# A change to a kernel

A Trainium2 kernel in raw Bass. Each change is traced through the code before it is run; then its result is given, and at the end why.

## The inputs

From the reference program:

~~~python
D_MODEL = 1024
BATCH = 1
SEQ = 2048
DEPTH = 2
CTX_LEN = 256
GRID_W = 64
EPS = 1e-6
N_DIR = 2
W_BRANCH = D_MODEL // 4
D_MIX = 4 * W_BRANCH
ML_HEADS = 4
ML_DH = W_BRANCH // ML_HEADS
ML_CHUNK = 128
DA_HEADS = 4
DA_V = W_BRANCH // DA_HEADS
DA_QK = DA_V // 2
Q_BLOCK = 128
ROPE_BASE = 10000.0
ROPE_AXIS = DA_QK // 2
SSM_HEADS = 4
SSM_P = W_BRANCH // SSM_HEADS
SSM_D_INNER = SSM_HEADS * SSM_P
SSM_GROUPS = 2
SSM_N = 128
SSM_CONV = 3
SSM_CHUNK = 128
SSM_XBC = SSM_D_INNER + 2 * SSM_GROUPS * SSM_N
HG_HEADS = 4
HG_DK = W_BRANCH // HG_HEADS
HG_DV = W_BRANCH // HG_HEADS
HG_CHUNK = 16
D_IN = sum(n for _, n in SEGMENTS)
kernel_name = "hybrid_mlstm_diffattn_ssd_hgrn2_prefix_dit"
F32 = jnp.float32
~~~

The reference program's inputs, by name, type and shape:

~~~text
x: float32 [1, 2048, 1024]
c: float32 [1, 1024]
ctx: float32 [1, 256, 1024]
c_ctx: float32 [1024]
w_mod: float32 [2, 1024, 3072]
b_mod: float32 [2, 3072]
norm_g: float32 [2, 1024]
w_in: float32 [2, 1024, 4632]
w_out: float32 [2, 1024, 1024]
ml_gate_b: float32 [2, 2, 2, 4]
ml_norm_g: float32 [2, 256]
da_lambda: float32 [2, 4, 32]
da_norm_g: float32 [2, 64]
ss_conv_w: float32 [2, 3, 768]
ss_conv_b: float32 [2, 768]
ss_dt_bias: float32 [2, 2, 4]
ss_a_log: float32 [2, 2, 4]
ss_d: float32 [2, 4]
ss_norm_g: float32 [2, 256]
hg_lower: float32 [2, 2, 256]
hg_norm_g: float32 [2, 256]
final_g: float32 [1024]
~~~

## The kernel

This version passes the check below. Parts that the changes do not touch are left out, as marked.

~~~python
from contextlib import ExitStack
import math
import numpy as np
import concourse.bass as bass
from concourse import mybir
F32 = mybir.dt.float32
BF16 = mybir.dt.bfloat16
ALU = mybir.AluOpType
ACT = mybir.ActivationFunctionType
AX = mybir.AxisListType
P = 128
D = 1024
SEQ = 2048
CTX = 256
DEPTH = 2
KT = D // P
CT = CTX // P
NT = (SEQ + CTX) // P
# ... lines 19 to 110 left out
class Kernel:
    def __init__(self, nc, ins, out, preset=()):
        self.preset = preset; self.nc, self.x, self.out, self.tag = nc, ins, out, "all"
        a = {name: nc.dram_tensor(name, shape, F32, kind="ExternalInput" if name in preset else "Internal").ap()
# ... lines 115 to 117 left out
        self.qa, self.qb = [nc.dram_tensor(name, (NT, P, 2 * H * P), BF16, kind="Internal").ap() for name in ("qa", "qb")]
# ... lines 119 to 129 left out
def modulation(k):
    nc = k.nc
    with ExitStack() as c:
        w = [k.sb(c, f"wm{b}", [P, KT, 512]) for b in range(2)]
        cc = k.sb(c, "cc", [P, 2, KT])
        t0 = k.sb(c, "t0", [P, 2, KT])
# ... lines 136 to 141 left out
        s = k.sems(c, "w_in0 w_in1 w_free small_in mod_mm mod_out act_step dve_step stores_done sigma_e sc_ready lb_e lb_l turns")
        with nc.Block() as block:
            @block.sync
            def _(sp):
# ... lines 146 to 154 left out
                for l in range(DEPTH):
                    wl = k.x["w_mod"][l].rearrange("(k p) n -> p k n", p=P)
                    with sp.Fori(0, 3) as i:
                        for b in range(2):
                            hold(sp, s["w_free"], i * 2 + (l * 6 + b + 1), s["turns"])
                            sp.dma_start(w[b][:], wl[:, :, bass.ds((i * 2 + b) * 512, 512)]).then_inc(s[f"w_in{b}"], 16)
# ... lines 161 to 172 left out
            def _(act):
                act.preload_act_table_set(TABLES)
                act.wait_ge(s["small_in"], 16 * 8)
                nc.scalar.activation(t0[:], cc[:], ACT.Exp, scale=-1.0).then_inc(s["sigma_e"], 1)
# ... lines 177 to 181 left out
            def _(dve):
# ... lines 183 to 188 left out
                st.then(nc.vector.tensor_scalar(t0[:], t0[:], 1.0, None, ALU.add))
                st.then(nc.vector.reciprocal(t0[:], t0[:]))
                nc.vector.tensor_tensor(sc[:].rearrange("p k a -> p a k"), cc[:], t0[:], ALU.mult).then_inc(s["sc_ready"], 1)
# ... lines 192 to 198 left out
                for l in range(DEPTH):
                    with dve.Fori(0, 3) as i:
                        for b in range(2):
# ... lines 202 to 204 left out
                            o = k.mod[:, l, bass.ds(m0, 4), :]
                            nc.vector.tensor_tensor(o, ps[b][:, 0:8].rearrange("p (m a) -> p m a", a=2),
                                                    bm[:, l, bass.ds(m0, 4)].unsqueeze(2).to_broadcast([P, 4, 2]),
# ... lines 208 to 224 left out
def hold(sp, sem, value, turns):
    sp.wait_ge(sem, value)
    sp.sem_inc(turns, 1)
def layer_input(k, l):
    if l == 0:
        return (k.x["ctx"][0].rearrange("(t p) n -> t p n", p=P), k.x["x"][0].rearrange("(t p) n -> t p n", p=P))
    return k.stream[0:CT], k.stream[CT:NT]
def projection(k, l):
# ... lines 233 to 239 left out
    order = sorted(gated)
    with ExitStack() as c:
# ... lines 242 to 255 left out
        s = k.sems(c, "w_in x_free small_in g_ready xn_ready xT_mm hT_ready block_mm act_step dve_step "
                      "exp_done e_free copied gated_done lf_neg lf_log lf_key kk_ready lf_neg2 lf_log2 lf_done "
                      + " ".join(f"bank_free{b}" for b in range(RING)) + " " + " ".join(f"st{n}" for n in range(10))
                      + " st_row0 st_row1 st_dt st_kk turns")
        own = list(s.values())
        s.update(k.queue_sems)
        def rounds(eng):
            for kind, first, n in ((1, 0, 1), (0, 1, (NT - CT) // 2)):
                with eng.Fori(0, n) as i:
                    yield i + first, kind, i * 2
        with nc.Block() as block:
            @block.gpsimd
            def _(gp):
# ... lines 269 to 271 left out
                for r, kind, i in rounds(gp):
                    for b in range(2):
                        gp.wait_ge(s["x_free"], r * 2 + (b + 1))
                        gp.dma_start(xt[b][:], (xc_ if kind else xl)[i + b]).then_inc(s[f"x_in{b}"], 16)
            @block.sync
            def _(sp):
# ... lines 278 to 287 left out
                for r, kind, i in rounds(sp):
                    for b in range(2):
                        t = r * 2 + b
                        for n, (c0, w) in enumerate(BLOCKS):
                            if plain[n] and n != 8:
                                hold(sp, s["copied"], r * 18 + (b * 9 + sum(bool(plain[m]) for m in range(n + 1))), s["turns"])
                            if n in gated:
                                hold(sp, s["gated_done"], r * 10 + (b * 5 + order.index(n) + 1), s["turns"])
                            if n == 8:
                                hold(sp, s["lf_done"], r * 2 + (b + 1), s["turns"])
                                hold(sp, s["kk_ready"], r * 2 + (b + 1), s["turns"])
# ... lines 299 to 313 left out
            def _(pe):
# ... lines 315 to 332 left out
                for r, kind, i in rounds(pe):
# ... lines 334 to 344 left out
            def _(act):
# ... lines 346 to 349 left out
                for r, kind, i in rounds(act):
# ... lines 351 to 402 left out
            def _(dve):
# ... lines 404 to 409 left out
                def modulate(r, b, kind):
                    dve.wait_ge(s["xT_mm"], r * 2 + (b + 1))
                    dve.sem_inc(s["x_free"], 1)
                    for q in range(KT):
                        ins = nc.vector.tensor_scalar(hT[b][:, q], ps[5 + q // 4][:, (q % 4) * P:(q % 4 + 1) * P],
                                                      G[:, q, kind:kind + 1], k.mod[:, l, q, kind:kind + 1],
                                                      ALU.mult, ALU.add)
                    ins.then_inc(s["hT_ready"], 1)
                for r, kind, i in rounds(dve):
                    modulate(r, 0, kind)
                    for b in range(2):
                        for n in range(10):
                            c0, w = BLOCKS[n]
                            if n == 5 and b == 0:
                                modulate(r, 1, kind)
# ... lines 425 to 468 left out
        self.place, self.per = {}, {}
# ... lines 470 to 492 left out
def gates(k, l):
    nc = k.nc
    with ExitStack() as c:
# ... lines 496 to 500 left out
        t0 = k.sb(c, "t0", [P, NT, 16])
# ... lines 502 to 509 left out
        R = k.sb(c, "R", [H, 2, 2, NT, P])
# ... lines 511 to 516 left out
        s = k.sems(c, "loaded raw_done e_done gate_done row_mm row_copied m_done mt_mm mt_copied end_mm end_copied "
                      "sum_mm arg_ready out_ready stored dve_step act_step gp_ready a_ready")
        col = lambda n: GT[:, :, GC[n]:GC[n] + 8]
        jobs = [(kind, d, q) for kind in range(2) for d in range(2) for q in range((NT + 3) // 4)]
        with nc.Block() as block:
            @block.sync
            def _(sp):
# ... lines 524 to 533 left out
                for d in range(2):
                    sp.dma_start(k.gr[:, 0, 4 * d:4 * d + 4].rearrange("t h p -> h t p"), NM[:, d]).then_inc(s["stored"], 16)
                    sp.dma_start(k.gr[:, 1, 4 * d:4 * d + 4].rearrange("t h p -> h t p"), R[:, 0, d]).then_inc(s["stored"], 16)
                sp.wait_ge(s["out_ready"], 1)
                sp.dma_start(k.gt.rearrange("t p n -> p t n"), GT[:]).then_inc(s["stored"], 16)
                sp.wait_ge(s["stored"], 16 * 5)
# ... lines 540 to 543 left out
            def _(dve):
# ... lines 545 to 547 left out
                for d in range(2):
                    h = slice(4 * d, 4 * d + 4)
                    V.tensor_tensor(li[:, :, h], gi[:, :, h], gb[:, d, 0].unsqueeze(1).to_broadcast([P, NT, H]), ALU.add)
                    V.tensor_tensor(t0[:, :, h], gi[:, :, 8 + 4 * d:12 + 4 * d],
                                    gb[:, d, 1].unsqueeze(1).to_broadcast([P, NT, H]), ALU.add)
                st.then(V.tensor_tensor(t0[:, :, 8:16], gd[:], dtb[:].unsqueeze(1).to_broadcast([P, NT, 8]), ALU.add))
                V.scalar_tensor_tensor(t1[:], t0[:], -1.0, t0[:], ALU.mult, ALU.min).then_inc(s["raw_done"], 1)
                dve.wait_ge(s["e_done"], 1)
                st.then(V.scalar_tensor_tensor(col("lf"), t0[:, :, 0:8], 0.0, t2[:], ALU.min, ALU.subtract))
# ... lines 557 to 562 left out
                st.then(V.scalar_tensor_tensor(col("dt"), t0[:, :, 8:16], 0.0, t2[:], ALU.max, ALU.add))
# ... lines 564 to 568 left out
                st.then(V.tensor_tensor_scan(f(M[:, 1, 0:CT])[:, ::-1], f(R[:, 1, 1, 0:CT])[:, ::-1],
                                             f(R[:, 0, 1, 0:CT])[:, ::-1], 0.0, ALU.add, ALU.max))
                st.then(V.tensor_tensor_scan(f(M[:, 1, CT:NT])[:, ::-1], f(R[:, 1, 1, CT:NT])[:, ::-1],
                                             f(R[:, 0, 1, CT:NT])[:, ::-1], M[:, 1, 0, 0:1], ALU.add, ALU.max))
# ... lines 573 to 579 left out
                st.then(V.tensor_copy(ms[:, CT:NT - 1, 4:8], me[:, CT + 1:NT, 4:8]))
# ... lines 581 to 595 left out
                V.tensor_tensor(col("ws"), col("ws"), col("dt"), ALU.mult).then_inc(s["out_ready"], 1)
            @block.scalar
            def _(act):
# ... lines 599 to 607 left out
                for n, (kind, d, q) in enumerate(jobs):
                    act.wait_ge(s["row_mm"], n + 1)
                    w = min(4, NT - 4 * q) * P
                    A(R[:, kind, d, 4 * q:4 * q + w // P].rearrange("h t p -> h (t p)"), ps[n % 4][0:H, 0:w], ACT.Copy) \
# ... lines 612 to 630 left out
            def _(pe):
# ... lines 632 to 634 left out
                for n, (kind, d, q) in enumerate(jobs):
                    if n >= 4:
                        pe.wait_ge(s["row_copied"], n - 3)
                    src = GT[:, :, GC["lf"]:GC["lf"] + 8] if kind else li[:]
# ... lines 639 to 661 left out
def tile_rounds(eng, backward):
    for first, n, base in ((0, 1, 0), (CT, (NT - CT) // 2, CT)):
        with eng.Fori(0, n) as i:
            for b in range(2):
                number = i * 2 + (first + b)
                yield number, (i * -2 + (base + 2 * n - 1 - b) if backward else number), b
# ... lines 668 to 740 left out
def states(k, l):
    nc = k.nc
    NLOAD = 9
    with ExitStack() as c:
# ... lines 745 to 755 left out
        S = [k.sb(c, f"S{b}", [P, STW]) for b in range(2)]
# ... lines 757 to 759 left out
        s = k.sems(c, "consts_in memsets zero_rows in0 in1 tile_done dve_step conv_gp conv_sum conv_exp conv_done "
                      "st_exp st_weighted st_stored0 st_stored1 xc_stored turns new_state act_step pe_step")
# ... lines 762 to 764 left out
        with nc.Block() as block:
            @block.sync
            def _(sp):
# ... lines 768 to 774 left out
                for slot, row in () if "xbc" in k.preset else ((1, 0), (CT, P + 1), (CT + 1, 0), (NT, P + 1)):
                    sp.dma_start(k.xbc[slot, row:row + 1], zero[:]).then_inc(s["zero_rows"], 16)
                sp.wait_ge(s["zero_rows"], 64) if "xbc" not in k.preset else None
                for n, t, b in tile_rounds(sp, True):
                    hold(sp, s["tile_done"], n * ENG + ENG, s["turns"])
# ... lines 780 to 868 left out
def mixing(k, l):
# ... lines 870 to 877 left out
    with ExitStack() as c:
# ... lines 879 to 887 left out
        S = two("S", [P, STW])
# ... lines 889 to 925 left out
        s = k.sems(c, "consts_in memsets in0 in1 tile_done dve_step act_step gp_step turns st_exp st_weighted "
# ... lines 927 to 938 left out
        with nc.Block() as block:
            @block.sync
            def _(sp):
# ... lines 942 to 945 left out
                for n, t, b in tile_rounds(sp, False):
                    hold(sp, s["tile_done"], n * ENG + ENG, s["turns"])
# ... lines 948 to 1294 left out
QG = 4
# ... lines 1296 to 1298 left out
def attention_keys(k, l, c, KA, KB, va):
    nc = k.nc
    ENG = 3
    with ExitStack() as c2:
# ... lines 1303 to 1315 left out
        s = k.sems(c2, "memsets in0 in1 v_in tile_done dve_step rotated high rest_ready mid low turn_mm qa_ready "
                       "k_copied qa_stored qb_stored turns act_step")
        NLOAD = 2
        with nc.Block() as block:
            @block.sync
            def _(sp):
# ... lines 1322 to 1326 left out
                for n, t, b in tile_rounds(sp, False):
                    hold(sp, s["tile_done"], n * ENG + ENG, s["turns"])
# ... lines 1329 to 1333 left out
            def _(gp):
                gp.memset(va[:, :, :, DH:DH + 1], 1.0)
                gp.memset(sQB[:, :, 2:4], 0.0)
                gp.memset(sKB[:, :, 2:4], 0.0).then_inc(s["turns"], 1)
                gp.wait_ge(s["turns"], 1)
                gp.memset(sKB[:, :, 2, 0:3], 1.0).then_inc(s["memsets"], 1)
            @block.vector
            def _(dve):
# ... lines 1342 to 1345 left out
                for n, t, b in tile_rounds(dve, False):
# ... lines 1347 to 1364 left out
                    for a, dst in ((0, KA), (1, KB)):
                        dve.wait_ge(s["turn_mm"], n * 3 + (a + 1))
                        V.tensor_copy(dst[:, :, bass.ds(t * P, P)],
# ... lines 1368 to 1373 left out
            def _(act):
                act.preload_act_table_set(TABLES)
                A = nc.scalar.activation
                act.sem_inc(s["qa_stored"], 16)
                act.sem_inc(s["qb_stored"], 16)
                act.wait_ge(s["memsets"], 1)
                for n, t, b in tile_rounds(act, False):
                    act.wait_ge(s["tile_done"], n * ENG + 2 * ENG)
                    act.wait_ge(s["rotated"], n + 1)
                    act.wait_ge(s["qb_stored"], n * 16 + 16)
                    rf = rot[:].rearrange("p a h x f -> p a h (x f)")
                    twice = lambda a: a.unsqueeze(2).to_broadcast([P, HM, 2, DQ])
                    A(sQA[:, :, 0:2], twice(rf[:, 0]), ACT.Copy)
                    A(sQA[:, :, 3], rf[:, 0], ACT.Copy)
                    A(sKA[:, :, 0:4:2], twice(rf[:, 1]), ACT.Copy)
                    A(sKB[:, :, 0], rf[:, 1], ACT.Copy).then_inc(s["high"], 1)
                    act.wait_ge(s["rest_ready"], n + 1)
                    A(sQA[:, :, 2], r1[:, 0], ACT.Copy)
                    A(sQB[:, :, 1], r1[:, 0], ACT.Copy)
                    A(sKA[:, :, 1], r1[:, 1], ACT.Copy)
                    A(sKB[:, :, 1], r1[:, 1], ACT.Copy).then_inc(s["mid"], 1)
                    act.wait_ge(s["low"], n + 1)
                    act.dma_start(k.qb[t], sQB[:].rearrange("p h a n -> p (h a n)")).then_inc(s["qb_stored"], 16)
                    act.wait_ge(s["turn_mm"], n * 3 + 3)
                    act.wait_ge(s["qa_stored"], n * 16 + 16)
                    A(oQA[:], k.bank[2][:].bitcast(BF16), ACT.Copy).then_inc(s["qa_ready"], 1)
                    act.wait_ge(s["qa_ready"], n + 1)
                    act.dma_start(k.qa[t], oQA[:]).then_inc(s["qa_stored"], 16)
                    act.sem_inc(s["tile_done"], 1)
                act.wait_ge(s["qa_stored"], 16 * (NT + 1))
                act.wait_ge(s["qb_stored"], 16 * (NT + 1))
            @block.tensor
            def _(pe):
                for n, t, b in tile_rounds(pe, False):
                    pe.wait_ge(s["tile_done"], n * ENG + 2 * ENG)
                    pe.wait_ge(s["low"], n + 1)
                    for a, src in enumerate((sKA, sKB, sQA)):
                        for h in range(HM):
                            ins = nc.tensor.transpose(k.bank[a][:].bitcast(BF16)[:, h * P:(h + 1) * P],
                                                      src[:, h].rearrange("p a n -> p (a n)"), idb[:])
                        ins.then_inc(s["turn_mm"], 1)
                    pe.wait_ge(s["turn_mm"], n * 3 + 3)
                    pe.sem_inc(s["tile_done"], 1)
        k.clear(s.values())
def attention(k, l):
    nc = k.nc
    lam_init = 0.8 - 0.6 * math.exp(-0.3 * l)
    scale = DQ ** -0.5
    with ExitStack() as c:
        KA = k.sb(c, "KA", [P, HM, NT * P], BF16)
        KB = k.sb(c, "KB", [P, HM, NT * P], BF16)
        va = k.sb(c, "va", [P, NT, H, DH + 1])
        attention_keys(k, l, c, KA, KB, va)
        k.tag += "m"
        two = lambda name, shape, dt=F32: [k.sb(c, f"{name}{b}", shape, dt) for b in range(2)]
        QA = two("QA", [P, QG, HM * P], BF16)
        QB = two("QB", [P, QG, HM * P], BF16)
        QT = two("QT", [P, QG * P], BF16)
        PT = [k.sb(c, f"PT{b}", [P, QG * P]) for b in range(3)]
        mxp = two("mxp", [P, QG, 3])
        mneg = two("mneg", [P, QG])
        mr = two("mr", [P, QG])
        rd = k.sb(c, "rd", [P, QG])
        om = two("om", [P, QG, DH])
        o = k.sb(c, "o", [P, QG, 256])
        sq = k.sb(c, "sq", [P, QG, 256])
        z = two("z", [P, QG, 256])
        ssq = k.sb(c, "ssq", [P, QG * H])
        gr = k.sb(c, "gr", [P, DH])
        lv = k.sb(c, "lv", [P, 4, DQ])
        lm = k.sb(c, "lm", [P, 4])
        eps = k.sb(c, "eps", [P, 1])
        idb = k.sb(c, "idb", [P, P], BF16)
        s = k.sems(c, "consts_in memsets in0 in1 dve_step act_step turns lam_dot lam_exp mx_mm mx_read qb_ready qt_mm "
                      "qt_copied st_mm exp_done pv_mm pv_read gp_step ssq_ready rstd_ready out_ready stored group_done ready")
        LAT = (QG, list(range(NT)), [(0, 1024), (1024, 2048), (2048, NT * P)])
        CTXG = (CT, list(range(CT)), [(0, CTX)])
        per = lambda shape: {"mx": HM * shape[0] * len(shape[2]), "hm": HM, "kt": HM * len(shape[1]), "one": 1}
        base = per(CTXG) if l == 0 else {"mx": 0, "hm": 0, "kt": 0, "one": 0}
        zero = {"mx": 0, "hm": 0, "kt": 0, "one": 0}
# ... lines 1454 to 1464 stand in the diff
                for out_, in_ in ((gr[:], k.x["da_norm_g"][l].unsqueeze(0).to_broadcast([P, DH])),
                                  (lv[:].rearrange("p a n -> p (a n)"),
                                   k.x["da_lambda"][l].rearrange("a n -> (a n)").unsqueeze(0).to_broadcast([P, 4 * DQ]))):
                    sp.dma_start(out_, in_).then_inc(s["consts_in"], 16)
                sp.sem_inc(s["group_done"], 2)
                for (nq, kts, units), cnt, b, r, t0, g in groups(sp):
                    hold(sp, s["group_done"], g + 1, s["turns"])
                    ts = bass.ds(t0, nq)
                    sp.dma_start(QA[b][:, 0:nq], k.qa[ts].rearrange("t p n -> p t n")).then_inc(s[f"in{b}"], 16)
# ... lines 1474 to 1482 stand in the diff
                st = Steps(gp, s["gp_step"])
                gp.memset(eps[:], EPS).then_inc(s["memsets"], 1)
                gp.wait_ge(s["ready"], 1)
                for (nq, kts, units), cnt, b, r, t0, g in groups(gp):
                    of = lambda a: a[:, 0:nq].rearrange("p q (h w) -> p (q h) w", h=H)
                    gp.wait_ge(s[f"in{b}"], r * (16 * NLOAD) + 16 * NLOAD)
                    st.then(V.tensor_tensor(of(z[b]), of(z[b]), gr[:].unsqueeze(1).to_broadcast([P, nq * H, DH]),
                                            ALU.mult))
                    gp.wait_ge(s["rstd_ready"], cnt("one", 1))
                    st.then(V.tensor_tensor(of(o), of(o), ssq[:, 0:nq * H].unsqueeze(2).to_broadcast([P, nq * H, DH]),
                                            ALU.mult))
                    V.tensor_tensor(o[:, 0:nq], o[:, 0:nq], z[b][:, 0:nq], ALU.mult).then_inc(s["out_ready"], 1)
                    gp.wait_ge(s["out_ready"], cnt("one", 1))
                    gp.sem_inc(s["group_done"], 1)
                    st.clear()
            @block.vector
            def _(dve):
                V = nc.vector
                st = Steps(dve, s["dve_step"])
                dve.sem_inc(s["stored"], 16)
                dve.wait_ge(s["consts_in"], 32)
                dve.wait_ge(s["memsets"], 1)
                st.then(V.tensor_tensor(lv[:, 0:4:2], lv[:, 0:4:2], lv[:, 1:4:2], ALU.mult))
                V.tensor_reduce(lm[:, 0:2], lv[:, 0:4:2], AX.X, ALU.add).then_inc(s["lam_dot"], 1)
                dve.wait_ge(s["lam_exp"], 1)
                st.then(V.tensor_tensor(lm[:, 2:3], lm[:, 1:2], lm[:, 0:1], ALU.subtract))
                st.then(V.tensor_scalar(lm[:, 3:4], lm[:, 2:3], lam_init, None, ALU.subtract))
                st.then(V.tensor_scalar(gr[:], gr[:], 1.0 - lam_init, None, ALU.mult))
                V.tensor_copy(idb[:], k.ident[:]).then_inc(s["ready"], 1)
                st.clear()
                for (nq, kts, units), cnt, b, r, t0, g in groups(dve):
                    U = len(units)
                    def maxima(hm):
                        p = hm % 2
                        for j in range(nq * U):
                            q, un = j // U, j % U
                            lo, hi = units[un]
                            dve.wait_ge(s["mx_mm"], cnt("mx", hm * nq * U + j + 1))
                            pair = (hm * nq * U + j) % 2
                            ins = V.tensor_reduce(mxp[p][:, q, un:un + 1],
                                                  k.psum[:, 1024 * pair:1024 * pair + hi - lo], AX.X, ALU.max)
                            ins.then_inc(s["mx_read"], 1)
                        dve.wait_ge(s["mx_read"], cnt("mx", (hm + 1) * nq * U))
                        st.then(V.tensor_reduce(mneg[p][:, 0:nq], mxp[p][:, 0:nq, 0:U], AX.X, ALU.max, negate=True))
                        if hm == 0:
                            dve.wait_ge(s[f"in{b}"], r * (16 * NLOAD) + 16 * NLOAD)
                        part = lambda i: QB[b][:, 0:nq, hm * P + 2 * DQ + i]
                        st.then(V.tensor_copy(part(0), mneg[p][:, 0:nq]))
                        st.then(V.tensor_tensor(mr[p][:, 0:nq], mneg[p][:, 0:nq], part(0), ALU.subtract))
                        st.then(V.tensor_copy(part(1), mr[p][:, 0:nq]))
                        V.tensor_tensor(part(2), mr[p][:, 0:nq], part(1), ALU.subtract).then_inc(s["qb_ready"], 1)
                    def outputs(hm):
                        h, m = hm // 2, hm % 2
                        dve.wait_ge(s["pv_mm"], cnt("kt", (hm + 1) * len(kts)))
                        acc = k.bank[6][:, 0:nq * 65].rearrange("p (q w) -> p q w", q=nq)
                        st.then(V.reciprocal(rd[:, 0:nq], acc[:, :, DH]))
                        if m:
                            st.then(V.tensor_scalar(rd[:, 0:nq], rd[:, 0:nq], lm[:, 3:4], None, ALU.mult))
                        elif h == 0:
                            dve.wait_ge(s["stored"], cnt("one", 1) * 16)
                        out_ = om[0] if m else om[1]
                        st.then(V.tensor_tensor(out_[:, 0:nq], acc[:, :, 0:DH],
                                                rd[:, 0:nq].unsqueeze(2).to_broadcast([P, nq, DH]), ALU.mult))
                        dve.sem_inc(s["pv_read"], 1)
                        if m:
                            st.then(V.tensor_tensor(o[:, 0:nq, h * DH:(h + 1) * DH], om[0][:, 0:nq], om[1][:, 0:nq], ALU.add))
                    maxima(0)
                    of = lambda a: a[:, 0:nq].rearrange("p q (h w) -> p (q h) w", h=H)
                    for hm in range(HM):
                        if hm + 1 < HM:
                            maxima(hm + 1)
                        outputs(hm)
                    st.then(V.tensor_tensor(sq[:, 0:nq], o[:, 0:nq], o[:, 0:nq], ALU.mult))
                    V.tensor_reduce(ssq[:, 0:nq * H], sq[:, 0:nq].rearrange("p q (h w) -> p (q h) w", h=H), AX.X, ALU.add) \
                        .then_inc(s["ssq_ready"], 1)
                    st.clear()
            @block.scalar
            def _(act):
                act.preload_act_table_set(TABLES)
                A = nc.scalar.activation
                act.wait_ge(s["lam_dot"], 1)
                A(lm[:, 0:2], lm[:, 0:2], ACT.Exp).then_inc(s["lam_exp"], 1)
                st = Steps(act, s["act_step"])
                act.wait_ge(s["memsets"], 1)
                for (nq, kts, units), cnt, b, r, t0, g in groups(act):
                    w = nq * P
                    NK = len(kts)
                    def turned(hm):
                        act.wait_ge(s["qt_mm"], cnt("hm", hm + 1))
                        A(QT[hm % 2][:, 0:w], k.bank[7][:].bitcast(BF16)[:, 0:w], ACT.Copy).then_inc(s["qt_copied"], 1)
                    turned(0)
                    for hm in range(HM):
                        for i in range(NK):
                            j = hm * NK + i
                            if i == NK - 1 and hm + 1 < HM:
                                turned(hm + 1)
                            act.wait_ge(s["st_mm"], cnt("kt", j + 1))
                            A(PT[j % 3][:, 0:w], k.bank[4 + j % 2][:, 0:w], ACT.Exp, scale=scale) \
                                .then_inc(s["exp_done"], 1)
# ... lines 1582 to 1588 stand in the diff
                pe.wait_ge(s["ready"], 1)
                for (nq, kts, units), cnt, b, r, t0, g in groups(pe):
                    w = nq * P
                    U = len(units)
                    NK = len(kts)
                    first = []
                    def unit(hm, j):
                        q, (lo, hi) = j // U, units[j % U]
                        x = hm * nq * U + j
                        if x >= 2:
                            pe.wait_ge(s["mx_read"], cnt("mx", x - 1))
                        for a in range(lo, hi, 512):
                            e = min(a + 512, hi)
                            ins = T(k.psum[:, 1024 * (x % 2) + a - lo:1024 * (x % 2) + e - lo],
                                    QA[b][:, q, hm * P:(hm + 1) * P], KA[:, hm, a:e], start=True, stop=True)
                        ins.then_inc(s["mx_mm"], 1)
                    def turn(hm):
                        pe.wait_ge(s["qb_ready"], cnt("hm", hm + 1))
                        if hm:
                            pe.wait_ge(s["qt_copied"], cnt("hm", hm))
                        for q in range(nq):
                            ins = nc.tensor.transpose(k.bank[7][:].bitcast(BF16)[:, q * P:(q + 1) * P],
                                                      QB[b][:, q, hm * P:(hm + 1) * P], idb[:])
                        ins.then_inc(s["qt_mm"], 1)
                    def scores(hm, i):
                        j = hm * NK + i
                        if i == 0:
                            pe.wait_ge(s["qt_copied"], cnt("hm", hm + 1))
                        kt = kts[i]
                        T(k.bank[4 + j % 2][:, 0:w], KA[:, hm, kt * P:(kt + 1) * P],
                          QA[b][:, 0:nq, hm * P:(hm + 1) * P], start=True, stop=False)
                        T(k.bank[4 + j % 2][:, 0:w], KB[:, hm, kt * P:(kt + 1) * P], QT[hm % 2][:, 0:w],
                          start=False, stop=True).then_inc(s["st_mm"], 1)
                    def values(j):
                        hm, i = j // NK, j % NK
                        pe.wait_ge(s["exp_done"], cnt("kt", j + 1))
                        if i == 0 and hm:
                            pe.wait_ge(s["pv_read"], cnt("hm", hm))
                        for q in range(nq):
                            ins = T(k.bank[6][:, q * 65:(q + 1) * 65], PT[j % 3][:, q * P:(q + 1) * P],
                                    va[:, kts[i], hm // 2], start=(i == 0 and q == 0), stop=(i == NK - 1),
                                    skip_group_check=True)
                        ins.then_inc(s["pv_mm"], 1)
                    pe.wait_ge(s[f"in{b}"], r * (16 * NLOAD) + 16 * NLOAD)
                    for j in range(nq * U):
                        unit(0, j)
                    turn(0)
                    for hm in range(HM):
                        todo = list(range(nq * U)) if hm + 1 < HM else []
                        for i in range(NK):
                            if i == NK - 1 and hm + 1 < HM:
                                for j in todo:
                                    unit(hm + 1, j)
                                todo = []
                                turn(hm + 1)
                            scores(hm, i)
                            if todo:
                                unit(hm + 1, todo.pop(0))
                            j = hm * NK + i
                            if j >= 1:
                                values(j - 1)
                    values(HM * NK - 1)
        k.clear(s.values())
def output(k, l):
    nc = k.nc
    last = l == DEPTH - 1
    ENG = 3
    with ExitStack() as c:
        two = lambda name, shape: [k.sb(c, f"{name}{b}", shape) for b in range(2)]
        W = k.sb(c, "W", [P, KT, D])
        y = two("y", [P, D])
        x = two("x", [P, D])
        yT = two("yT", [P, KT, P])
        o = two("o", [P, D])
        gate = k.sb(c, "gate", [P, 2, D])
        fg = k.sb(c, "fg", [P, D])
        eps = k.sb(c, "eps", [P, 1])
        sm = k.sb(c, "sm", [P, 4])
        s = k.sems(c, "consts_in in0 in1 tile_done turn_mm turn_copied out_mm summed normed stored0 stored1 turns "
                      "act_step dve_step memsets")
        xc_, xl = layer_input(k, l)
        loops = (((0, 1, 1),) if not last else ()) + ((CT if not last else 0, (NT - CT) // 2, 0),)
        def rounds(eng):
            for first, n, kind in loops:
                with eng.Fori(0, n) as i:
                    for b in range(2):
                        yield i * 2 + (first + b), b, i * 2 + ((0 if kind else CT) + b), i * 2 + b, kind
        with nc.Block() as block:
            @block.sync
            def _(sp):
# ... lines 1679 to 1685 left out
                for n, b, t, ti, kind in rounds(sp):
                    hold(sp, s["tile_done"], n * ENG + ENG, s["turns"])
                    sp.dma_start(y[b][:], k.y[t]).then_inc(s[f"in{b}"], 16)
                    sp.dma_start(x[b][:], (xc_ if kind else xl)[ti]).then_inc(s[f"in{b}"], 16)
# ... lines 1690 to 1693 left out
            def _(pe):
                pe.wait_ge(s["consts_in"], 64)
                for n, b, t, ti, kind in rounds(pe):
# ... lines 1697 to 1711 left out
            def _(dve):
# ... lines 1713 to 1715 left out
                for n, b, t, ti, kind in rounds(dve):
                    dve.wait_ge(s["tile_done"], n * ENG + 2 * ENG)
                    dve.wait_ge(s[f"in{b}"], per_buffer(n, b, 2))
                    dve.wait_ge(s[f"stored{b}"], per_buffer(n, b, 1))
                    for a in range(2):
                        dve.wait_ge(s["out_mm"], n * 2 + (a + 1))
                        sl = slice(a * 512, (a + 1) * 512)
                        st.then(V.tensor_tensor(o[b][:, sl], k.bank[2 + a][:], gate[:, kind, sl], ALU.mult))
# ... lines 1724 to 1733 left out
            def _(act):
# ... lines 1735 to 1737 left out
                for b in range(2):
                    act.sem_inc(s[f"stored{b}"], 16)
                act.wait_ge(s["memsets"], 1)
                for n, b, t, ti, kind in rounds(act):
# ... lines 1742 to 1748 left out
                    if last:
# ... lines 1750 to 1753 left out
                        act.dma_start(k.out[0].rearrange("(t p) n -> t p n", p=P)[ti], o[b][:]) \
                            .then_inc(s[f"stored{b}"], 16)
                    else:
                        act.dma_start(k.stream[t], o[b][:]).then_inc(s[f"stored{b}"], 16)
                    act.sem_inc(s["tile_done"], 1)
                    st.clear() if last else None
                for b in range(2):
                    act.wait_ge(s[f"stored{b}"], 16 * ((NT - CT * last) // 2 + 1))
# ... lines 1762 to 1791 left out
def kernel(**inputs):
# ... lines 1793 to 1796 left out
    for name, a in [(n, np.ascontiguousarray(inputs[n])) for n in IN_NAMES] + list(dram_constants().items()):
        arrays[f"in_{name}"] = a
        ins[name] = nc.dram_tensor(f"in_{name}", a.shape, mybir.dt.from_np(a.dtype), kind="ExternalInput").ap()
    out = nc.dram_tensor("out", (1, SEQ, D), F32, kind="ExternalOutput").ap()
# ... lines 1801 to 1803 left out
~~~

## The check

Each version is built for the chip and then run in the instruction-level simulator with its race detector on. The run must end, and the outputs must be finite and agree with the reference within bounds. A version can fail by a data race, a semaphore race, a deadlock, NaN or inf, wrong values, a read of memory that it has not written, or a refusal by the build. The simulator fills memory that was never written with NaN and refuses most reads of bytes that still belong to an earlier tile. The race detector takes semaphore waits and drains, with what follows from them, as order. Queue order serves between TensorE's matmuls and transposes, except in the row-tile case below; on another engine it does not order a compute instruction's write after an earlier compute instruction's read, whatever the distance. It also counts as data races, when nothing orders them, two engines on one PSUM bank and 32-partition quadrant, reads included; two matmuls from different row tiles of one tiling mode into one bank and quadrant; and two Pool instructions in which different Q7 cores both read or both write the same 16 partitions, the cores being counted from each operand's start partition. A wait on an engine's compute instruction covers its earlier compute instructions. Most reads of SBUF or PSUM bytes last written under another tensor's name are refused, padding included.

## Change 1, to the kernel above

~~~diff
--- before.py
+++ after.py
@@ -1454,11 +1454,11 @@
         NLOAD = 3
         def groups(eng):
             if l == 0:
-                yield CTXG, (lambda kind, i: i), 0, 0, 0, 0
+                yield CTXG, (lambda kind, i: i), 1, 0, 0, 0
             with eng.Fori(0, (NT - CT) // (2 * QG)) as i:
                 for b in range(2):
                     yield (LAT, (lambda kind, j: (i * 2) * per(LAT)[kind] + (b * per(LAT)[kind] + base[kind] + j)),
-                           b, i + (1 if l == 0 and b == 0 else 0), i * (2 * QG) + (CT + b * QG), i * 2 + (b + base["one"]))
+                           b, i + (1 if l == 0 and b == 1 else 0), i * (2 * QG) + (CT + b * QG), i * 2 + (b + base["one"]))
         with nc.Block() as block:
             @block.sync
             def _(sp):
@@ -1474,9 +1474,6 @@
                     sp.dma_start(QB[b][:, 0:nq], k.qb[ts].rearrange("t p n -> p t n")).then_inc(s[f"in{b}"], 16)
                     sp.dma_start(z[b][:, 0:nq], k.u[ts, :, OFF["da_z"]:OFF["da_z"] + 256].rearrange("t p n -> p t n")) \
                         .then_inc(s[f"in{b}"], 16)
-                    hold(sp, s["out_ready"], cnt("one", 1), s["turns"])
-                    sp.dma_start(k.y[ts, :, 256:512].rearrange("t p n -> p t n"), o[:, 0:nq]).then_inc(s["stored"], 16)
-                sp.wait_ge(s["stored"], 16 * ((NT - CT) // QG + base["one"] + 1))
             @block.gpsimd
             def _(gp):
                 V = nc.gpsimd
@@ -1582,7 +1579,11 @@
                     act.wait_ge(s["ssq_ready"], cnt("one", 1))
                     st.then(A(ssq[:, 0:nq * H], ssq[:, 0:nq * H], ACT.Ln, scale=1.0 / DH, bias=eps[:]))
                     A(ssq[:, 0:nq * H], ssq[:, 0:nq * H], ACT.Exp, scale=-0.5).then_inc(s["rstd_ready"], 1)
+                    act.wait_ge(s["out_ready"], cnt("one", 1))
+                    act.dma_start(k.y[bass.ds(t0, nq), :, 256:512].rearrange("t p n -> p t n"), o[:, 0:nq]) \
+                        .then_inc(s["stored"], 16)
                     st.clear()
+                act.wait_ge(s["stored"], 16 * ((NT - CT) // QG + base["one"] + 1))
             @block.tensor
             def _(pe):
                 T = nc.tensor.matmul
~~~

### Trace

1. Hunks in order.
- `groups`: the context group moves from buffer 0 to buffer 1, and the `+1` on the round number `r` moves from `b == 0` to `b == 1`. This touches QA, QB, z, `in0` and `in1`.
- sync: `hold` on `out_ready`, the store of `o` to `k.y`, and the final `stored` wait are removed.
- scalar: a wait on `out_ready`, the same store and the final `stored` wait are added around `st.clear()`.

2. Load counts. There are (18-2)/8 = 2 trips, and each group adds 48 to one `in` semaphore.
- Layer 0: context has b=1, r=0 and waits in1 >= 48. Trip 0: b=0, r=0 waits in0 >= 48; b=1, r=1 waits in1 >= 96. Trip 1: in0 >= 96, in1 >= 144. Increments are two rounds on in0 and three on in1, so they match.
- Layer 1: r=i for both buffers, giving 48 then 96 on each, with two rounds apiece.

3. The removed `hold` on `out_ready` kept sync from loading group g+1 before group g ended. What guards the loads now? Only `hold(sp, s["group_done"], g + 1, ...)`. The semaphore starts at 2 and Pool adds 1 per group. Groups 0 and 1 load at once; group 2 needs 3 (group 0 done), group 3 needs 4 (group 1 done), group 4 needs 5 (group 2 done). That is safe only if group g shares a buffer with g-2. Layer 0 buffers run 1,0,1,0,1; layer 1 runs 0,1,0,1. The old order 0,0,1,0,1 would have collided, but the first hunk removes that.

4. Does `group_done` cover every user of the buffer? Pool increments it after waiting on `out_ready`, whose instruction follows `rstd_ready`, then `ssq_ready`, then the vector work, which waited for the last `pv_mm`. That matmul follows all PE reads of QA[b] and all transposes of QB[b]. The vector writes to QB precede `ssq_ready`; Pool's use of z[b] precedes `out_ready`. The reload is ordered after all of them.

5. Can a wait on in1 be met by a later round? Group g+2 increments it only after group g is done, when the Pool, vector and PE waits of group g have passed. With two groups in flight, each has its own semaphore, as the Trainium skill's DMA page asks for in-flight buffers. `group_done` mixes sync's +2 with Pool's +1, but Pool's first increment follows loads issued after the +2.

6. The moved store. It reads `o[:, 0:nq]` after `act.wait_ge(s["out_ready"], cnt("one", 1))`. In layer 0 the values are 1; then 2, 3; then 4, 5. Layer 1 gives 1 to 4. Pool adds one per group, and its next one needs an activation `rstd_ready` issued after this wait. `t0` comes from the scalar engine's own loop: 0 with nq=2, then 2, 6, 10, 14 with nq=4, ending at tile 18. DRAM and SBUF shapes are unchanged, and a plain DMA from ACT is HWDGE.

7. Is `o` overwritten too soon? The vector engine waits `stored` >= `cnt("one", 1) * 16` at hm=0: 16 for group 0 from its own increment, 32 for group 1 after store 0, up to 80 for group 4. Its first write of `o` is at hm=1. The same wait protects `ssq` from the next reduce, since store g-1 followed Pool's last read. One store is in flight at a time, so no partial counts mix.

8. Does the scalar wait close a cycle? `out_ready` of group g needs Pool, which needs `in`, `ready` and `rstd_ready`; the scalar engine has already issued the last. PE and vector may run ahead into group g+1 and stall on `qt_copied` or `mx_mm`, but Pool does not need them. Activation then resumes with `turned(0)`. No cycle forms; only overlap is lost.

9. Endings. Scalar waits 16*(4+1+1) = 96 in layer 0 (initial 16 plus five stores) and 80 in layer 1 (16 plus four). Sync ends after its last load, whose completion gp, vector and PE wait for. `turns` is only incremented in this function, so its lower count matters to no wait. `Steps.clear` and `k.clear` have bodies left out; the new DMA adds nothing to `act_step`.

10. Early loading of buffer 1 reads qa, qb and u, produced by earlier blocks; `attention_keys` waits for both stored counts. QA[1] keeps its name, and its slices are filled to nq before use.

11. The riskiest new access is the prefetch into QA, QB and z during the preceding group. It is closed by the `group_done` hold with strictly alternating buffers. No fault was found, so a pass is forecast.

Verdict before the run: it passes the check (chance of passing: 92 in 100).

### Result

The version passed the check.

## Why change 1 passed

A near version failed with a data race:

~~~text
RaceCondition: Single-core race (core 0)
WRITE(attention0m_QA0) without proper synchronization with prior op WRITE(attention0m_QA0) that updates attention0m_in0 to 16, but this WRITE only waited on attention0m_in0 >= 0 since its last clear or decrement (304 increments before that are not counted). Both are SDMA packets (numbered per (queue, engine) ring, over the whole run, in the order their producers registered them): prior is packets on HWDGE queue of SP (qSPDynamicHW) engines 0,1,2,3,4,5,6,7,8,9,10,11,12,13,14,15 (#680 on engine 0); current is packets on HWDGE queue of SP (qSPDynamicHW) engines 0,1,2,3,4,5,6,7,8,9,10,11,12,13,14, [cut]
[cut]
~~~

From that version to this one:

~~~diff
--- before.py
+++ after.py
@@ -1455,9 +1455,9 @@
         def groups(eng):
             if l == 0:
-                yield CTXG, (lambda kind, i: i), 0, 0, 0, 0
+                yield CTXG, (lambda kind, i: i), 1, 0, 0, 0
             with eng.Fori(0, (NT - CT) // (2 * QG)) as i:
                 for b in range(2):
                     yield (LAT, (lambda kind, j: (i * 2) * per(LAT)[kind] + (b * per(LAT)[kind] + base[kind] + j)),
-                           b, i + (1 if l == 0 and b == 0 else 0), i * (2 * QG) + (CT + b * QG), i * 2 + (b + base["one"]))
+                           b, i + (1 if l == 0 and b == 1 else 0), i * (2 * QG) + (CT + b * QG), i * 2 + (b + base["one"]))
         with nc.Block() as block:
             @block.sync
~~~

The easiest place to break was the load of a group's QA, QB and z while the previous group is still in flight. Once the `out_ready` hold has left sync, only `hold(sp, s["group_done"], g + 1, s["turns"])` guards the loads. Because the semaphore starts at 2, groups 0 and 1 both load at once, so the line holds only if neighbouring groups use different buffers. `yield CTXG, (lambda kind, i: i), 1, 0, 0, 0` makes the layer 0 order 1, 0, 1, 0, 1, and the `+1` under `b == 1` gives in1 the rounds 0, 1, 2 and in0 the rounds 0, 1.

The near version keeps the context group on buffer 0, so the order is 0, 0, 1, 0, 1. Group 1's load of `QA[0]` can then be issued before group 0's has landed. The message says this: a WRITE of `attention0m_QA0` against a prior WRITE of it that updates `attention0m_in0` to 16, with a wait only on >= 0. Both are on SP's queue, and the DMA skill page states that two DMAs on one queue are not ordered; only the completion semaphore orders them. In the passing version group 2 reuses buffer 1 after `group_done` reaches 3, which follows the waits of group 0 on in1 >= 48.

On a chip. No chip run of this version is shown, and a pass in the simulator leaves that open.

The trace in hindsight. The forecast was right. Step 3 decided it: starting value 2, hold of g + 1, and the buffer orders 1,0,1,0,1 against 0,0,1,0,1; it even named the collision that the near version hit. Steps 2 and 4 supply the round counts (48, 96, 144) and the chain to `group_done`. Recounted, the final `stored` values are 96 and 80, as step 9 says. Step 9 leans on the left-out bodies of `Steps.clear` and `k.clear`, and step 10 on the printed end of `attention_keys`; step 4 rests on the scalar lines from `ssq_ready` to `rstd_ready`, which the diff prints. The result settles, for the simulator, the doubts over the clears, the moved store and a cycle through the scalar wait.

To carry over. When a wait that kept a DMA queue one group behind is removed, recount the remaining credit semaphore and list the buffer of every group in order, including a peeled first group: with a credit of two, neighbours must use different buffers.
